# A change to a kernel

A Trainium2 kernel in raw Bass. Each change is traced through the code before it is run; then its result is given, and at the end why.

## The inputs

From the reference program:

~~~python
D_MODEL = 1024
BATCH = 1
SEQ = 512
DEPTH = 2
DEC_BATCH = 8
DEC_SEQ = 1
PAST_LEN = 4096
PAGE_SIZE = 128
MIX_W = D_MODEL
W_A = MIX_W // 2
W_B = MIX_W - W_A
H_A = 8
HD_A = W_A // H_A
H_B = 8
HD_B = W_B // H_B
CHUNK = 128
CONV_W = 4
C_RG = 8.0
D_FF = 2816
PLE_DIM = 256
IN_W = 2 * W_A + 2 * W_B
EPS = 1e-6
kernel_name = "hymba_gmlp_rglru_macaron_decoder_step"
_drawn_inputs = setup_inputs
def setup_inputs(seed: int = 0) -> dict:
    key = jax.random.key(seed)
    ks = iter(jax.random.split(key, 48))
    f32 = jnp.float32
    def nrm(shape, scale):
        return jax.random.normal(next(ks), shape, f32) * scale
    def gain(shape):
        return 1.0 + 0.05 * jax.random.normal(next(ks), shape, f32)
    x_prompt = nrm((BATCH, SEQ, D_MODEL), 1.0)
    x_sample = nrm((DEC_BATCH, DEC_SEQ, D_MODEL), 1.0)
    state_h = nrm((DEPTH, DEC_BATCH, W_B), 0.5)
    state_conv = nrm((DEPTH, DEC_BATCH, CONV_W - 1, W_B), 1.0)
    p_prompt = nrm((DEPTH, BATCH, SEQ, PLE_DIM), 1.0)
    p_sample = nrm((DEPTH, DEC_BATCH, DEC_SEQ, PLE_DIM), 1.0)
    u_a = jax.random.uniform(next(ks), (DEPTH, W_B), f32, minval=0.9, maxval=0.999)
    a0 = u_a ** (1.0 / C_RG)
    lam = jnp.log(a0) - jnp.log1p(-a0)
    return {
        "x_prompt": x_prompt, "x_sample": x_sample,
        "state_h": state_h, "state_conv": state_conv,
        "p_prompt": p_prompt, "p_sample": p_sample,
        "n_ffn1": gain((DEPTH, D_MODEL)),
        "w_ffn1_gate": nrm((DEPTH, D_MODEL, D_FF), D_MODEL ** -0.5),
        "w_ffn1_up": nrm((DEPTH, D_MODEL, D_FF), D_MODEL ** -0.5),
        "w_ffn1_down": nrm((DEPTH, D_FF, D_MODEL), D_FF ** -0.5),
        "n_mix": gain((DEPTH, D_MODEL)),
        "w_in": nrm((DEPTH, D_MODEL, IN_W), D_MODEL ** -0.5),
        "ln_v_g": gain((DEPTH, W_A)),
        "ln_v_b": nrm((DEPTH, W_A), 0.02),
        "w_s": nrm((DEPTH, H_A, CHUNK, CHUNK), CHUNK ** -0.5),
        "b_s": gain((DEPTH, H_A, CHUNK)),
        "conv_w": nrm((DEPTH, CONV_W, W_B), CONV_W ** -0.5),
        "conv_b": nrm((DEPTH, W_B), 0.02),
        "w_r": nrm((DEPTH, H_B, HD_B, HD_B), HD_B ** -0.5),
        "b_r": nrm((DEPTH, W_B), 0.02),
        "w_i": nrm((DEPTH, H_B, HD_B, HD_B), HD_B ** -0.5),
        "b_i": nrm((DEPTH, W_B), 0.02),
        "lam": lam,
        "w_out": nrm((DEPTH, MIX_W, D_MODEL), MIX_W ** -0.5),
        "n_ffn2": gain((DEPTH, D_MODEL)),
        "w_ffn2_gate": nrm((DEPTH, D_MODEL, D_FF), D_MODEL ** -0.5),
        "w_ffn2_up": nrm((DEPTH, D_MODEL, D_FF), D_MODEL ** -0.5),
        "w_ffn2_down": nrm((DEPTH, D_FF, D_MODEL), D_FF ** -0.5),
        "n_ple": gain((DEPTH, D_MODEL)),
        "w_ple_gate": nrm((DEPTH, D_MODEL, D_MODEL), D_MODEL ** -0.5),
        "w_ple_proj": nrm((DEPTH, PLE_DIM, D_MODEL), PLE_DIM ** -0.5),
        "n_final": gain((D_MODEL,)),
    }
def setup_inputs(seed=0):
    import zlib
    import numpy as np
    out = dict(_drawn_inputs(seed))
    spreads = {}
    factors = {'ln_v_b': 2.88, 'b_r': 8.0, 'b_i': 7.075, 'n_ffn2': 2.68, 'n_ple': 19.723}
    for name, (base, spread) in spreads.items():
        noise = np.random.default_rng([zlib.crc32(name.encode()), seed]).standard_normal(out[name].shape)
        drawn = base * np.exp(spread * noise) if base else spread * noise
        out[name] = __import__('jax').numpy.asarray(drawn.astype(out[name].dtype))
    for name, factor in factors.items():
        out[name] = (out[name] * factor).astype(out[name].dtype)
    return out
~~~

## The kernel

This version passes the check below. Parts that the changes do not touch are left out, as marked.

~~~python
from contextlib import ExitStack
import concourse.bass as bass
from concourse import mybir
F32 = mybir.dt.float32
F32R = mybir.dt.float32r
ALU = mybir.AluOpType
ACT = mybir.ActivationFunctionType
AX = mybir.AxisListType
P = 128
DEPTH, SEQ, NSAMP, DM, DFF, PLE = 2, 512, 8, 1024, 2816, 256
WA = WB = 512
CONV = 4
CHUNK = 128
HD = 64
TOK = SEQ + NSAMP
HALF = TOK // 2
XT = DM // P
MT = WA // P
NCH = SEQ // CHUNK
# ... lines 20 to 26 left out
V_AFTER = 3
# ... lines 28 to 45 left out
G_PP = G_F2 + FFN_UNITS
# ... lines 47 to 58 left out
V_GF = V_G + DEPTH * 4 * XT
# ... lines 60 to 62 left out
V_CW = V_BI + DEPTH * MT
# ... lines 64 to 70 left out
NS = S_CS + 3 * NSAMP
THIRDS = tuple(l * GROUPS + g + 2 for l in range(DEPTH) for g in (G_F1, G_F2))
FOURTHS = tuple(t + 1 for t in THIRDS)
# ... lines 74 to 79 stand in the diff
def down_pairs(c):
    return DOWN_PAIRS if c else 0
def tiles_of(c):
# ... lines 83 to 85 left out
SUM_AT = ({3: 0, 1: 1, 2: 2, 4: 3}, {1: 0, 3: 1, 2: 2, 4: 3})
# ... lines 87 to 107 left out
def trunk(nc, weights, x_in, p_in, vecs_in, ln_in, bs_in, ws_in, bd_in, sc_in, sh_in,
          y_out, st_out, v_out):
    ctx = ExitStack()
    with ctx:
        def sb(name, shape, dt=F32):
            return ctx.enter_context(nc.sbuf_tensor(name, shape, dt))
        def sem(name):
            return ctx.enter_context(nc.semaphore(name))
# ... lines 116 to 130 left out
        rstd_b = sb("rstd_b", [P, TOK])
# ... lines 132 to 149 left out
        rs_sum = sum2_home[:, 0:TOK]
# ... lines 151 to 159 left out
        ident = sb("ident", [P, P])
        ones = sb("ones", [P, P])
        small = sb("small", [P, 64])
# ... lines 163 to 171 left out
        XRW = TOK + CONV - 1
        xc, at = region(0, MT, TOK)
        gt, at = region(at, MT, TOK)
        proj, _ = region(0, XT, TOK)
        xr, at = region(at, 2, XRW)
        praw, _ = region(at, 2, TOK)
        vt, at = region(at, NCH + 1, WA)
# ... lines 179 to 195 left out
        vstd = small[:, 34:39]
        vrstd = small[:, 40:45]
        scratch = small[:, 48:49]
        tap = small[:, 50:50 + NSAMP]
        bst = sb("bst", [P, 5, 6])
        main = [ctx.enter_context(nc.psum_tensor(f"main{i}", [P, 2, 512], F32)) for i in range(2)]
        aux = [ctx.enter_context(nc.psum_tensor(f"aux{i}", [P, 2, 512], F32)) for i in range(2)]
        vbank = [aux[0][:, 0, :], aux[0][:, 1, :], aux[1][:, 0, :], aux[1][:, 1, :]]
# ... lines 204 to 240 left out
        unit = sem("unit")
# ... lines 242 to 252 left out
        xhi = sem("xhi")
        xlo = sem("xlo")
        x_tmp = sem("x_tmp")
        x_new = sem("x_new")
# ... lines 257 to 262 stand in the diff
        hf_s = sem("hf_s")
        hhi = sem("hhi")
        hlo = sem("hlo")
        ri = sem("ri")
# ... lines 267 to 289 left out
        pst = sem("pst")
        last_s = sem("last_s")
        last_ev = sem("last_ev")
        y_s = sem("y_s")
# ... lines 294 to 299 stand in the diff
            return ps[:, :, 0:HALF]
        def halves(ap):
            return ap.rearrange("p (a b) -> p a b", a=2)
# ... lines 303 to 307 left out
        A1, A2 = slice(0, HALF), slice(HALF, TOK)
        SIG_HI = (MIXW - 3 * HALF, 2 * MT * TOK + 2 * XRW, 3 * HALF, 4 * 3 * HALF)
        SIG_LO = (MIXW - 6 * HALF, 0, 3 * 3 * HALF, 2 * 3 * HALF)
        def sig_all(k, lo):
            at = (SIG_LO if lo else SIG_HI)[k]
            return sig[:, at:at + 3 * HALF]
        def sig_of(i, k, lo):
            at = (SIG_LO if lo else SIG_HI)[k] + (i - 1) * HALF
            return sig[:, at:at + HALF]
# ... lines 317 to 319 left out
        def u2(T_):
            at = 2 * MT * TOK - HALF if T_ % 2 == 0 else 2 * MT * TOK + CONV - 1
            return mix[:, at:at + HALF]
        p5 = mix[:, 2 * MT * TOK + XRW + CONV - 1:2 * MT * TOK + XRW + CONV - 1 + HALF]
        def p1(T_):
            at = 2 * MT * TOK + (T_ % 2) * XRW + CONV - 1 + HALF
            return mix[:, at:at + HALF]
# ... lines 327 to 347 left out
        def Z(G, T_):
            return aux[0][:, (main_slot(G) + T_) % 2, 0:HALF]
        def down_bank(G, which, c, j):
            if c < DOWN_CHUNKS:
                return main[(main_slot(G) + first_of[c + 1] - 1) % 2] if j else aux[1]
            if j == 0 or (j == XT - 1 and not which):
                return aux[1]
# ... lines 355 to 372 left out
        def add_square(eng, stat, o):
            n = stat * XT + o
            eng.wait_ge(sq_s, n + 1)
            if o == 1:
                if stat:
                    eng.wait_ge(st1, stat)
                eng.tensor_tensor(rs_sum, sq(n - 1), sq(n), ALU.add).then_inc(ssum_s, 1)
            else:
                eng.wait_ge(ssum_s, stat * SUMS + o - 1)
                eng.tensor_tensor(rs_sum, rs_sum, sq(n), ALU.add).then_inc(ssum_s, 1)
# ... lines 383 to 413 left out
        def _(pool):
            pool.memset(ident[:, :], 0.0).then_inc(const_s, 1)
            pool.memset(ones[:, :], 1.0).then_inc(const_s, 1)
            pool.memset(small[:, :], EPS).then_inc(const_s, 1)
# ... lines 418 to 488 left out
            def add(f, c, q):
                h = slice(q * KH, (q + 1) * KH)
# ... lines 491 to 493 left out
            def gates(l, which):
# ... lines 495 to 497 left out
                for c in range(len(FFN_CHUNKS)):
# ... lines 499 to 505 left out
                    for t in range(tiles_of(c)):
# ... lines 507 to 518 left out
                        if c == DOWN_CHUNKS and t == 5:
                            pool.wait_ge(unit, n + 2 * DOWN_PAIRS)
# ... lines 521 to 532 left out
            for l in range(DEPTH):
# ... lines 534 to 538 left out
                S = slice(P - 32, P)
# ... lines 540 to 546 left out
                sums(4 * l + 2)
                gates(l, 1)
                pool.wait_ge(evac, l * GROUPS + G_F2 + FFN_UNITS - XT)
                pool.dma_start(praw, p_in[l]).then_inc(p_s, 16)
                sums(4 * l + 3)
                sums(4 * l + 4)
            pool.wait_ge(rb_s, 4 * DEPTH + 1)
            pool.wait_ge(yg, Y_POOL)
            for o in range(Y_POOL):
                pool.tensor_tensor(x[:, o, 0:HALF], proj[:, o, 0:HALF], rstd_b[:, 0:HALF], ALU.mult).then_inc(y_p, 1)
        @block.tensor
        def _(pe):
            def acc(ps, s, kts, hi, lo, order=None, k_wait=None, mids=None, col0=0):
                for a, k in enumerate(order or range(kts)):
                    if k_wait is not None:
                        k_wait(a)
                    w = slice(col0 + k * P, col0 + (k + 1) * P)
                    for b, (ww, xx) in enumerate(((w_hi, hi), (w_hi, lo), (w_lo, hi))):
                        for q in range(2):
                            last = pe.matmul(ps[:, q, 0:HALF], ww[:, s, w], xx[:, k, q * HALF:(q + 1) * HALF],
                                             start=(a == 0 and b == 0), stop=(a == kts - 1 and b == 2))
                    if mids and a in mids:
                        mids[a]()
                return last
# ... lines 571 to 577 left out
                elif not (isinstance(G, int) and G < 2):
                    pe.wait_ge(evac, G - 1)
            def stat1(stat):
# ... lines 581 to 590 stand in the diff
                    for b, xx in enumerate((hi_x, lo_x)):
                        pe.matmul(ps, hi_w[:, w], xx(k), start=(start and k == 0 and b == 0),
                                  stop=False, skip_group_check=True)
                if low is not None:
                    pe.wait_ge(*low)
                for k in range(KH):
                    last = pe.matmul(ps, lo_w[:, k * P:(k + 1) * P], hi_x(k), start=False,
                                     stop=(stop and k == KH - 1), skip_group_check=True)
                return last
            def ffn(l, which, u0, g0):
                stat = 4 * l + 2 * which
                n, G, h = l * UNITS + u0, l * GROUPS + g0, l * HT + which * (HT0 + XT)
                x_hi, x_lo = xparts(l)
# ... lines 604 to 606 left out
                a11 = part(x_hi, 0, A1), part(x_lo, 0, A1)
                a12 = part(x_hi, KH, A1), part(x_lo, KH, A1)
                a22 = part(x_hi, KH, A2), part(x_lo, KH, A2)
# ... lines 610 to 616 left out
                def hidden_sum(c, i):
                    at = SUM_AT[c][i]
                    return lambda k: sum_hi(l, k)[:, at, :], lambda k: sum_lo(k)[:, at, :]
                def gate_w(T_, half):
                    w = slice(half * HB, (half + 1) * HB)
                    return w_hi[:, gate_slot(T_), w], w_lo[:, gate_slot(T_), w]
                def slot_w(slot, half):
                    w = slice(half * HB, (half + 1) * HB)
                    return w_hi[:, slot, w], w_lo[:, slot, w]
                def lead():
                    for j, k in LATE if stat else OPENING:
# ... lines 628 to 636 left out
                        w = slice(k * P, (k + 1) * P)
                        for b, (ww, xx) in enumerate(((w_hi, x_hi), (w_hi, x_lo), (w_lo, x_hi))):
                            for q in range(2):
                                last = pe.matmul(bank(G + j)[:, q, 0:HALF], ww[:, j, w],
                                                 xx[:, k, q * HALF:(q + 1) * HALF],
                                                 start=(k == 0 and b == 0), stop=(k == XT - 1 and b == 2))
                        if k == XT - 1:
# ... lines 644 to 655 stand in the diff
                    tiles = tiles_of(c)
                    if first:
                        lead()
# ... lines 659 to 699 left out
                    def P3(t):
                        pe.wait_ge(hib_s, S + t + 1)
                        product(Z(G, S + t), wx_part(S + t, 0), wx_part(S + t, 1),
                                *(hidden_sum(c - 1, 4) if down(t) else s4), False, True,
                                low=(wlo, n + 2 * t + 2)).then_inc(unit, 2)
# ... lines 705 to 725 left out
                    def down_part(j, k0, k1, wait_h=False):
                        ps = down_bank(G, which, c, j)
                        slot = j % SLOTS if last else 3 - j
                        for k in range(k0, k1):
                            if wait_h:
                                pe.wait_ge(hlo, h + k + 1)
                            at = k if last else k // 2 + KH * (k % 2)
# ... lines 733 to 740 left out
                    if not last:
# ... lines 742 to 751 left out
                        down_part(0, whole - 1, whole, True).then_inc(unit, 1)
                        down_part(1, 2, whole).then_inc(unit, 1)
                        n, G, h, S = d + 2, D + 2, h + whole, S + tiles
                    else:
# ... lines 756 to 763 left out
                        down_part(0, whole - 1, whole, True).then_inc(unit, 1)
                        down_part(1, whole - 1, whole).then_inc(unit, 1)
                        for j in range(2, XT):
# ... lines 767 to 771 left out
                            down_part(j, 0, whole).then_inc(unit, 1)
            def lru_gates(l, m):
# ... lines 774 to 780 left out
                for g in range(2):
                    for q in range(2):
                        last = pe.matmul(aux[g][:, q, 0:HALF], bd[:, g, m, :],
                                         xc[:, m, q * HALF:(q + 1) * HALF], start=True, stop=True)
                last.then_inc(ri, 1)
            for l in range(DEPTH):
                N, G0 = l * UNITS, l * GROUPS
                x_hi, x_lo = xparts(l)
                ffn(l, 0, U_F1, G_F1)
                stat = 4 * l + 1
                for m in range(MT):
# ... lines 792 to 794 left out
                    kw, mids = None, None
                    if m == 0:
                        kw = lambda a: pe.wait_ge(xlo, XT * stat + a + 1)
                        mids = {7: lambda: stat1(stat)}
                    if m == 3:
                        mids = {6: lambda: lru_gates(l, 0)}
                    acc(main[main_slot(G)], m, XT, x_hi, x_lo, k_wait=kw, mids=mids).then_inc(unit, 1)
                    if m == 1:
                        pe.wait_ge(mask_s, l + 1)
                        for t in range(MT):
                            for j in range(2):
                                last = pe.matmul(aux[0][HD * j:HD * (j + 1), 1, t * CHUNK:(t + 1) * CHUNK],
                                                 ones[:, 0:HD], ws[:, 2 * t + j, :], start=True, stop=True)
                        last.then_inc(rsum, 1)
                def output_gate(m):
# ... lines 810 to 812 left out
                    acc(main[main_slot(G)], n % SLOTS, XT, x_hi, x_lo,
                        mids={6 if m < V_AFTER - 1 else 4: lambda: lru_gates(l, m + 1)} if m < V_AFTER else None).then_inc(unit, 1)
# ... lines 815 to 819 left out
                for u in range(MT):
                    weights_in(N + U_V + u)
                    for kk in range(2):
                        k = 2 * u + kk
                        for b, (ww, xx) in enumerate(((w_hi, x_hi), (w_hi, x_lo), (w_lo, x_hi))):
                            for t in range(NCH + 1):
                                c = t * P if t < NCH else TOK - P
                                last = pe.matmul(vbank[t] if t < NCH else vs, xx[:, k, c:c + P],
                                                 ww[:, (U_V + u) % SLOTS, kk * WA:(kk + 1) * WA],
                                                 start=(k == 0 and b == 0), stop=(k == XT - 1 and b == 2))
                    last.then_inc(unit, 1)
                for m in range(V_AFTER, MT):
                    output_gate(m)
                for m in range(MT):
# ... lines 834 to 836 left out
                    acc(main[main_slot(G)], m, XT, x_hi, x_lo).then_inc(unit, 1)
# ... lines 838 to 846 left out
                    pe.matmul(aux[m % 2][:, 1, 0:NSAMP], vt[:, NCH, m * P:(m + 1) * P],
                              ident[:, P - NSAMP:P], start=True, stop=True).then_inc(sg, 1)
                n, G, par = N + U_OUT, G0 + G_OUT, main_slot(G0 + G_OUT)
                with pe.Fori(0, 2) as i:
                    for j in range(4):
# ... lines 852 to 856 left out
                        acc(main[(par + j) % 2], j, XT, *hparts(l),
                            order=Y_ORDER, k_wait=kw).then_inc(unit, 1)
                ffn(l, 1, U_F2, G_F2)
                stat = 4 * l + 3
                for u in range(4):
# ... lines 862 to 869 left out
                    for o in range(2):
                        last = acc((main if u % 2 else aux)[o if not u % 2 else (main_slot(G0 + G_PP) + o) % 2],
                                   n % SLOTS, 2, pe_hi, pe_lo, col0=2 * P * o)
                    last.then_inc(unit, 1)
# ... lines 874 to 876 left out
                for j in range(XT if l + 1 < DEPTH else XT - 1):
                    weights_in(n + j)
                    free_main(G + j)
                    acc(main[main_slot(G + j)], j % SLOTS, XT, x_hi, x_lo,
                        k_wait=(lambda a: pe.wait_ge(xlo, XT * stat + a + 1)) if j == 0 else None).then_inc(unit, 1)
# ... lines 882 to 884 left out
            for q in range(2):
                for k in range(XT):
                    w = slice(k * P, (k + 1) * P)
                    for b, (ww, xx) in enumerate(((w_hi, x_hi), (w_hi, x_lo), (w_lo, x_hi))):
                        last = pe.matmul(main[main_slot(G + XT - 1)][:, q, 0:HALF], ww[:, s, w],
                                         xx[:, k, q * HALF:(q + 1) * HALF],
                                         start=(k == 0 and b == 0), stop=(k == XT - 1 and b == 2))
                last.then_inc(last_s, 1)
            pe.wait_ge(ssum_s, SUMS * (4 * DEPTH + 1) - 1)
            for q in range(2):
# ... lines 895 to 897 left out
                pe.matmul(aux[1][:, q, 0:HALF], ones[:, :], sq(XT - 1)[:, h], start=False, stop=True).then_inc(st1, 1)
        @block.scalar
        def _(act):
            def hi(n, s, wait_used=True):
# ... lines 902 to 904 left out
                if wait_used and n >= SLOTS:
                    act.wait_ge(unit, n - (SLOTS - 1))
                c = used(n)
                act.activation(w_hi[:, s, 0:c], raw[:, s, 0:c], ACT.Copy).then_inc(whi, 1)
            def prep(stat, o):
                n = stat * XT + o
                if 0 < stat < 4 * DEPTH:
                    act.activation(xparts(stat // 4)[0][:, o, :], x[:, o, :], ACT.Copy,
                                   scale=gain(stat, o)).then_inc(xhi, 1)
# ... lines 914 to 916 left out
                if stat == 4 * DEPTH:
                    act.activation(proj[:, o, :], x[:, o, :], ACT.Copy,
                                   scale=vecs[:, V_GF + o:V_GF + o + 1]).then_inc(yg, 1)
            def x21(stat, k):
                act.wait_ge(sx_raw, 4 * (KH * ((stat // 2)) + k))
                act.activation(x21g, x[:, k, A2], ACT.Copy, scale=gain(stat, k)).then_inc(sx_t, 1)
            def sigma_hi(stat, k):
                f = (stat // 2)
                act.wait_ge(sx_raw, 4 * (KH * f + k + 1))
                act.activation(sig_all(k, False), sig_raw3, ACT.Copy).then_inc(sx_hi, 1)
                act.activation(sig4[:, 0, k, :], sig_raw(4), ACT.Copy).then_inc(sx_hi, 1)
            def gate_cut(n, T_):
                act.wait_ge(raw_in[n % SLOTS], 16 * (n // SLOTS + 1))
                act.activation(w_lo[:, gate_slot(T_), :], raw[:, n % SLOTS, :], ACT.Copy,
                               scale=-1.0).then_inc(gate_neg, 1)
                act.activation(w_hi[:, gate_slot(T_), :], raw[:, n % SLOTS, :], ACT.Copy).then_inc(gate_hi, 1)
            def hi12(n, T_):
                act.wait_ge(t12, 2 * T_ + 2)
                act.activation(w_hi[:, 3, :], tau12, ACT.Copy).then_inc(whi, 2)
            def hi34(n, T_):
                act.wait_ge(wlo, n + 1)
                act.activation(w_hi[:, 2, :], tau34, ACT.Copy).then_inc(hi34_s, 1)
            def down_hi(n, slot):
                act.wait_ge(raw_in[n % SLOTS], 16 * (n // SLOTS + 1))
                act.activation(w_hi[:, slot, :], raw[:, n % SLOTS, :], ACT.Copy).then_inc(whi, 1)
            def sums_hi(l, f, c, i):
                act.wait_ge(sh_raw, 3 * sums_of(f, c, i))
                act.activation(sum_hi(l, i), sum_raw(i), ACT.Copy).then_inc(sh_hi, 1)
            def hi_b(n, T_):
                act.wait_ge(raw_in[(n + 1) % SLOTS], 16 * ((n + 1) // SLOTS + 1))
                act.activation(wx_part(T_, 0), raw_up(n, 1), ACT.Copy).then_inc(hib_s, 1)
            def split_second(n, T_):
                act.wait_ge(unit, n - 2)
                gate_cut(n + 2, T_ + 1)
            def ahead(j, n, T_):
                if j == 1:
                    act.wait_ge(unit, n - 3)
                    gate_cut(n, T_)
            tables = [0]
            def table(func):
                if tables[0]:
                    act.wait_ge(table_s, tables[0])
                act.activation(scratch, eps, func).then_inc(table_s, 1)
# ... lines 960 to 965 stand in the diff
                act.activation(rstd_b[:, q * HALF:(q + 1) * HALF], aux[1][:, q, 0:HALF], ACT.Sqrt,
                               scale=1.0 / DM, bias=eps).then_inc(std_s, 1)
            def function(G, func, src, dst):
                act.wait_ge(evac, G + 1)
                act.activation(dst, src, func).then_inc(f_s, 1)
            def h_lead(l, G, k):
                act.wait_ge(evac, G + 2 * k + 2)
                act.activation(hparts(l)[0][:, k, :], T(2 + k), ACT.Copy).then_inc(hhi, 1)
            def ffn(l, which, u0, g0):
# ... lines 975 to 977 left out
                for c, whole in enumerate(FFN_CHUNKS):
                    first, last = c == 0, c == DOWN_CHUNKS
                    pairs, tiles = down_pairs(c), tiles_of(c)
                    if first:
                        S0 = n + 2 * LEAD
                        if stat == 0:
                            x21(stat, 0)
# ... lines 985 to 999 stand in the diff
                            x21(stat, 2)
                            sigma_hi(stat, 2)
                            x21(stat, 3)
                            root(stat)
                            ahead(1, S0, S)
                            split_second(S0, S)
                            function(G, ACT.Silu, T(0), T(1))
                            sigma_hi(stat, 3)
                            h_lead(l, G, 0)
                            function(G + 2, ACT.Silu, T(0), T(1))
                        else:
                            hi(n + AHEAD, AHEAD)
                            sigma_hi(stat, 0)
                            x21(stat, 1)
                            sigma_hi(stat, 1)
                            x21(stat, 2)
                            root(stat)
                            ahead(1, S0, S)
                            split_second(S0, S)
                            function(G, ACT.Silu, T(0), T(1))
                            sigma_hi(stat, 2)
# ... lines 1021 to 1023 left out
                            sigma_hi(stat, 3)
# ... lines 1025 to 1028 left out
                    def copy_p1(t):
# ... lines 1030 to 1032 left out
                        act.activation(p1(S + t), X(G, S + t), ACT.Copy).then_inc(p1_copy, 1)
                    def copy_u2(t):
# ... lines 1035 to 1039 left out
                        act.activation(u2(S + t), X(G, S + t), ACT.Copy).then_inc(u2_copy, 1)
                    def copy_p5(t):
# ... lines 1042 to 1044 left out
                        act.activation(p5, Z(G, S + t), ACT.Copy).then_inc(p5_copy, 1)
                    def gate(t):
# ... lines 1047 to 1049 left out
                        elif last:
# ... lines 1051 to 1056 left out
                    def h_hi(t):
# ... lines 1058 to 1061 left out
                        act.activation(hparts(l)[0][:, k, :], T(2 + (S + t) % 2), ACT.Copy).then_inc(hhi, 1)
# ... lines 1063 to 1068 left out
                    if first:
                        act.wait_ge(unit, n)
# ... lines 1071 to 1080 left out
                    else:
                        act.wait_ge(unit, n - 1)
                        hi12(n, S)
                        hi_b(n, S)
                        act.wait_ge(unit, n)
# ... lines 1086 to 1106 left out
                    for g in range(1, tiles - 1):
                        act.wait_ge(unit, n + 2 * g)
# ... lines 1109 to 1150 left out
            def lru_sigmoids(l, m):
                c = l * MT + m
                act.wait_ge(ri, c + 1)
                act.activation(halves(T(m)), pair(aux[0]), ACT.Sigmoid, bias=vec(V_BR, l, m)).then_inc(ri_ev, 1)
                if m >= 2:
                    act.wait_ge(ix_s, c - 1)
                act.activation(halves(sq(m)), pair(aux[1]), ACT.Sigmoid, bias=vec(V_BI, l, m)).then_inc(ri_ev, 1)
            def cut_y(l, a, src, k):
                act.wait_ge(hf_s, products_of(l, l * HT + HT0) + a + 1)
                act.activation(hparts(l)[0][:, k, :], src, ACT.Copy).then_inc(hhi, 1)
# ... lines 1161 to 1165 left out
            for o in range(XT):
# ... lines 1167 to 1170 left out
                act.activation(parts[0][0][:, o, :], x[:, o, :], ACT.Copy, scale=gain(0, o)).then_inc(xhi, 1)
                if o == 0:
                    act.wait_ge(raw_first, 16)
                    act.activation(w_hi[:, 0, 0:HB], raw[:, 0, 0:HB], ACT.Copy).then_inc(whi_first, 1)
                    act.wait_ge(raw_in[0], 16)
                    act.activation(w_hi[:, 0, HB:], raw[:, 0, HB:], ACT.Copy).then_inc(whi, 1)
# ... lines 1177 to 1184 left out
            for l in range(DEPTH):
# ... lines 1186 to 1188 left out
                for m in range(MT):
# ... lines 1190 to 1193 left out
                    act.activation(xc[:, m, 0:SEQ], xr[:, m % 2, 0:SEQ], ACT.Identity, bias=vec(V_CB, l, m),
                                   scale=vecs[:, V_CW + c * CONV:V_CW + c * CONV + 1]).then_inc(ca_s, 1)
# ... lines 1196 to 1205 left out
                for m in range(MT):
# ... lines 1207 to 1210 left out
                    act.activation(T(m), T(m), ACT.Exp, scale=lam8[:, 0, c:c + 1]).then_inc(la, 1)
                hi(N + U_V + AHEAD, (U_V + AHEAD) % SLOTS)
                for m in range(MT):
                    act.wait_ge(lw, 3 * (l * MT + m + 1))
                    act.activation(lru[m], lru[m], ACT.Sqrt).then_inc(lr, 1)
# ... lines 1216 to 1218 left out
                act.wait_ge(unit, N + U_V + MT)
                vs = main[main_slot(G0 + G_GT + V_AFTER) ^ 1][:, 0, :]
                for t in range(NCH + 1):
                    act.activation(vt[:, t, :], vbank[t] if t < NCH else vs, ACT.Gelu_apprx_tanh,
                                   scale=rstd_t[:, t:t + 1]).then_inc(v_ev, 1)
# ... lines 1224 to 1226 left out
                act.activation(vstd, mv[:, :, 1], ACT.Sqrt, bias=eps).then_inc(va, 1)
# ... lines 1228 to 1237 left out
                table(ACT.Sqrt)
                for o in range(XT):
# ... lines 1240 to 1244 left out
                    if o == KH + 1:
                        sigma_hi(4 * l + 2, 0)
                        x21(4 * l + 2, 1)
                ffn(l, 1, U_F2, G_F2)
                for u in range(4):
                    hi(N + U_PP + u + AHEAD, (u + AHEAD) % 4)
                    if u % 2 == 0:
                        act.wait_ge(unit, N + U_PP + u + 1)
                        for o in range(2):
                            act.activation(halves(proj[:, 2 * u + o, :]), pair(aux[o]), ACT.Copy).then_inc(pp_ev, 1)
# ... lines 1255 to 1263 left out
                if l + 1 < DEPTH:
                    table(ACT.Sqrt)
                    x21(4 * l + 4, 0)
            act.wait_ge(ssum_s, SUMS * 4 * DEPTH + XT - 3)
            for q in range(2):
                h = slice(q * HALF, (q + 1) * HALF)
# ... lines 1270 to 1276 left out
            act.activation(proj[:, XT - 1, :], x[:, XT - 1, :], ACT.Copy,
                           scale=vecs[:, V_GF + XT - 1:V_GF + XT]).then_inc(yg, 1)
        @block.vector
        def _(dve):
# ... lines 1281 to 1286 left out
            def x_lo(stat, o):
                dve.wait_ge(xhi, stat * XT + o + 1)
                hi_, lo_ = xparts(stat // 4)
                dve.scalar_tensor_tensor(lo_[:, o, :], x[:, o, :], gain(stat, o), hi_[:, o, :],
# ... lines 1291 to 1298 stand in the diff
                dve.wait_ge(hhi, count)
                hi_, lo_ = hparts(l)
                dve.tensor_tensor(lo_[:, bass.ds(k, 1), :], tmp[:, 3:4, :], hi_[:, bass.ds(k, 1), :],
                                  ALU.subtract).then_inc(hlo, 1)
            def softplus(part):
# ... lines 1304 to 1311 left out
                if part == 1:
                    dve.wait_ge(lama, 1)
                    lam(dve.tensor_scalar(lt[:, 0, :], lt[:, 1, :], 2.0, None, ALU.add))
                    lam(dve.reciprocal(lt[:, 2, :], lt[:, 0, :]))
# ... lines 1316 to 1328 left out
            def sums_raw(f, c, i):
                at = 3 * sums_of(f, c, i) - 3
# ... lines 1331 to 1339 left out
                dve.tensor_tensor(to[:, 0:2, :], v[:, 0:4:3, :] if c == 0 else v[:, 1:3, :],
                                  v[:, a + 1:a + 2, :].broadcast_to([P, 2, HALF]), ALU.subtract).then_inc(sh_raw, 1)
            def sums_raw2(f, c, i):
                at = 3 * sums_of(f, c, i) - 3
# ... lines 1344 to 1346 left out
                dve.wait_ge(sh_raw, at + 1)
                dve.scalar_tensor_tensor(to[:, 2, :], v[:, a, :], -1.0, to[:, SUM_AT[c][1], :],
                                         ALU.mult, ALU.subtract).then_inc(sh_raw, 1)
                dve.wait_ge(sh_raw, at + 2)
# ... lines 1351 to 1359 left out
            def sigma(stat, k):
                at = KH * ((stat // 2)) + k
                dve.wait_ge(sx_t, at + 1)
                if at:
                    dve.wait_ge(sx_lo, 2 * at)
# ... lines 1365 to 1368 left out
                dve.wait_ge(sx_raw, 4 * at + 1)
                dve.scalar_tensor_tensor(sig_raw(2), x[:, k, A1], neg_gain(stat, k), sig_raw(1),
                                         ALU.mult, ALU.subtract).then_inc(sx_raw, 1)
                dve.wait_ge(sx_raw, 4 * at + 3)
                dve.scalar_tensor_tensor(sig_raw(4), x[:, k + KH, A1], neg_gain(stat, k + KH), sig_raw(2),
                                         ALU.mult, ALU.subtract).then_inc(sx_raw, 1)
            def sigma_lo(stat, k):
                at = KH * ((stat // 2)) + k
                dve.wait_ge(sx_hi, 2 * at + 1)
                dve.tensor_tensor(sig_all(k, True), sig_raw3, sig_all(k, False), ALU.subtract).then_inc(sx_lo, 1)
                dve.wait_ge(sx_hi, 2 * at + 2)
# ... lines 1380 to 1415 left out
            def ffn(l, which, u0, g0):
# ... lines 1417 to 1419 left out
                R = [rstd_b[:, A1], rstd_b[:, A2]]
                for c, whole in enumerate(FFN_CHUNKS):
                    first, last = c == 0, c == DOWN_CHUNKS
                    pairs, tiles = down_pairs(c), tiles_of(c)
                    if first:
                        def gate_out(k, n=n, G=G):
                            dve.wait_ge(unit, n + 2 * k + 1)
                            dve.tensor_tensor(halves(T(0)), pair(bank(G + 2 * k)), halves(rstd_b[:, :]),
                                              ALU.mult).then_inc(evac, 1)
                        def hidden_out(k, n=n, G=G, fs=fs):
                            dve.wait_ge(unit, n + 2 * k + 2)
                            dve.wait_ge(f_s, fs + k + 1)
                            dve.tensor_tensor(halves(T(2 + k)), pair(bank(G + 2 * k + 1)), halves(T(1)),
                                              ALU.mult).then_inc(evac, 1)
                        def hidden_lo(k, h=h):
                            dve.wait_ge(hhi, h + k + 1)
                            hi_, lo_ = hparts(l)
# ... lines 1437 to 1444 stand in the diff
                            hidden_out(0)
                            sigma_lo(stat, 1)
                            sigma(stat, 2)
                            tau1(S0, S)
                            sigma_lo(stat, 2)
                            sigma(stat, 3)
                            tau2(S0, S)
                            sigma_lo(stat, 3)
                        elif which:
# ... lines 1454 to 1457 left out
                            rstd(stat)
# ... lines 1459 to 1463 left out
                            tau1(S0, S)
                            tau2(S0, S)
                        else:
# ... lines 1467 to 1470 left out
                            rstd(stat)
# ... lines 1472 to 1477 left out
                            tau1(S0, S)
                            tau2(S0, S)
# ... lines 1480 to 1521 left out
                    def c12(t):
                        dve.wait_ge(unit, n + 2 * t + 2)
# ... lines 1524 to 1560 left out
                    def down_out(j):
                        dve.wait_ge(unit, d + j + 1)
                        free(2 + j)
                        dve.scalar_tensor_tensor(halves(T(2 + j)), pair(down_bank(G, which, c, j)), 0.5,
                                                 halves(rstd_b[:, :]), ALU.mult, ALU.mult).then_inc(evac, 1)
# ... lines 1566 to 1711 left out
            for l in range(DEPTH):
# ... lines 1713 to 1731 left out
                for m in range(V_AFTER):
                    dve.wait_ge(unit, N + gate_unit(m) + 1)
# ... lines 1734 to 1781 left out
                for m in range(V_AFTER, MT):
                    dve.wait_ge(unit, N + gate_unit(m) + 1)
# ... lines 1784 to 1789 left out
                for m in range(MT):
                    c = l * MT + m
                    dve.wait_ge(unit, N + U_U + m + 1)
# ... lines 1793 to 1796 left out
                    dve.scalar_tensor_tensor(T(2)[:, 0:SEQ].rearrange("p (n i) -> p n i", n=NCH),
                                             aux[m % 2][:, 0, :].rearrange("p (n i) -> p n i", n=NCH), vec(V_LG, l, m),
                                             bs[:, m:m + 1, :].broadcast_to([P, NCH, CHUNK]),
                                             ALU.mult, ALU.add).then_inc(sg_ev, 1)
                    step(dve.tensor_scalar(T(2)[:, SEQ:TOK], aux[m % 2][:, 1, 0:NSAMP], vec(V_LG, l, m),
# ... lines 1802 to 1812 left out
                for o in range(XT):
                    dve.wait_ge(unit, N + U_OUT + o + 1)
                    dve.tensor_tensor(halves(x[:, o, :]), pair(main[main_slot(G0 + G_OUT + o)]),
                                      halves(x[:, o, :]), ALU.add).then_inc(evac, 1)
                    lo(N + U_OUT + o + AHEAD, (o + AHEAD) % 4)
                    x_lo(4 * l + 2, o)
# ... lines 1819 to 1825 left out
                for u in range(4):
                    dve.wait_ge(unit, N + U_PP + u + 1)
                    for o in range(2 if u % 2 else 0):
                        dve.tensor_copy(halves(proj[:, 2 * u + o, :]),
                                        pair(main[(main_slot(G0 + G_PP) + o) % 2])).then_inc(evac, 1)
                    lo(N + U_PP + u + AHEAD, (u + AHEAD) % SLOTS)
                rstd(4 * l + 3)
                dve.wait_ge(pp_ev, 4 * (l + 1))
                for o in range(XT if l + 1 < DEPTH else XT - 1):
                    dve.wait_ge(unit, N + U_PG + o + 1)
                    scaled(T(0), main_slot(G0 + G_PG + o), evac)
                    if o and l + 1 < DEPTH:
                        x_lo(4 * l + 4, o - 1)
# ... lines 1839 to 1844 left out
                if l + 1 < DEPTH:
                    lo(N + UNITS + 2, 2)
                    x_lo(4 * l + 4, XT - 1)
                    sigma(4 * l + 4, 0)
            o = XT - 1
            H = [slice(q * HALF, (q + 1) * HALF) for q in range(2)]
            for q in range(2):
                dve.wait_ge(last_s, q + 1)
                dve.tensor_tensor(T(0)[:, H[q]], main[main_slot(DEPTH * GROUPS - 1)][:, q, 0:HALF],
                                  rstd_b[:, H[q]], ALU.mult).then_inc(last_ev, 1)
                dve.wait_ge(f_s, DEPTH * FS + q)
                dve.tensor_tensor(T(2)[:, H[q]], T(1)[:, H[q]], proj[:, o, H[q]], ALU.mult).then_inc(x_tmp, 1)
                dve.wait_ge(x_tmp, DEPTH * XT + q)
                dve.tensor_tensor(x[:, o, H[q]], x[:, o, H[q]], T(2)[:, H[q]], ALU.add).then_inc(x_new, 1)
            for q in range(2):
                dve.wait_ge(std_s, 4 * DEPTH + 1 + q)
                dve.reciprocal(rstd_b[:, H[q]], rstd_b[:, H[q]]).then_inc(rb_s, 1)
            dve.wait_ge(rb_s, 4 * DEPTH + 2)
            dve.wait_ge(yg, XT)
            def scale_out(q, o0, o1):
                by = rstd_b[:, H[q]].rearrange("p (a b) -> p a b", a=1).broadcast_to([P, o1 - o0, HALF])
                dve.tensor_tensor(x[:, o0:o1, H[q]], proj[:, o0:o1, H[q]], by, ALU.mult).then_inc(y_s, 1)
            scale_out(0, 3, 4)
            scale_out(0, 4, 6)
# ... lines 1869 to 1871 left out
def weight_stream(w):
    import numpy as np
    out = np.zeros((TOTAL, P, UNIT), np.float32)
    at = 0
    def put(block):
        nonlocal at
        out[at, :, :block.shape[1]] = block
        at += 1
# ... lines 1880 to 1893 left out
    for l in range(DEPTH):
# ... lines 1895 to 1909 left out
        for u in range(XT // 2):
            pair = [columns(w["w_ple_proj"][l], 2 * u + o, 0, PLE // P) for o in range(2)]
            put(np.concatenate(pair, 1))
        for o in range(XT):
            put(columns(w["w_ple_gate"][l], o, 0, XT))
    assert at == TOTAL
    return out
def kernel(**inputs):
# ... lines 1918 to 1923 left out
    def tokens(prompt, sample, tiles):
        rows = np.concatenate([prompt, sample], 0)
        return np.ascontiguousarray(rows.T.reshape(tiles, P, TOK).transpose(1, 0, 2))
# ... lines 1927 to 1966 left out
~~~

## The check

Each version is built for the chip and then run in the instruction-level simulator with its race detector on. The run must end, and the outputs must be finite and agree with the reference within bounds. A version can fail by a data race, a semaphore race, a deadlock, NaN or inf, wrong values, a read of memory that it has not written, or a refusal by the build. The simulator fills memory that was never written with NaN and refuses most reads of bytes that still belong to an earlier tile.

## Change 1, to the kernel above

~~~diff
--- before.py
+++ after.py
@@ -74,6 +74,7 @@
 LEAD = 2
 KH = XT // 2
 HB = KH * P
+TB = HALF // 4
 DOWN_PAIRS = KH - 1
 DOWN_CHUNKS = sum(t == XT for t in FFN_CHUNKS)
 TILES = HT0 - LEAD + DOWN_CHUNKS * DOWN_PAIRS
@@ -257,6 +258,9 @@
         st1 = sem("st1")
         std_s = sem("std_s")
         rb_s = sem("rb_s")
+        rcol_s = sem("rcol_s")
+        rwide_s = sem("rwide_s")
+        rcopy_s = sem("rcopy_s")
         rt_s = sem("rt_s")
         table_s = sem("table_s")
         f_s = sem("f_s")
@@ -294,6 +298,14 @@
         y_p = sem("y_p")
         yg = sem("yg")
         out_s = sem("out_s")
+        def tokens(b):
+            return slice(b * TB, (b + 1) * TB)
+        def stat_col(b, n=1):
+            return aux[1][0:TB, 0, 2 * P + TB + b:2 * P + TB + b + n]
+        def rcol(b, n=1):
+            return small[0:TB, 4 + b:4 + b + n]
+        def wide(q):
+            return aux[1][:, q, 0:HALF]
         def bank(g):
             return aux[0] if g in THIRDS else aux[1] if g in FOURTHS else main[main_slot(g)]
         def pair(ps):
@@ -581,10 +593,20 @@
                 if stat == 0:
                     pe.wait_ge(const_s, 6)
                 pe.wait_ge(ssum_s, SUMS * (stat + 1))
+                if stat == 0:
+                    for b in range(8):
+                        last = pe.matmul(stat_col(b), rs_sum[:, tokens(b)], ones[:, 0:1], start=True, stop=True)
+                    last.then_inc(st1, 1)
+                    return
                 for q in range(2):
                     last = pe.matmul(aux[1][:, q, 0:HALF], ones[:, :], rs_sum[:, q * HALF:(q + 1) * HALF],
                                      start=True, stop=True)
                 last.then_inc(st1, 1)
+            def widen(q):
+                for b in range(4 * q, 4 * q + 4):
+                    last = pe.matmul(wide(q)[:, tokens(b - 4 * q)], rcol(b).broadcast_to([TB, P]), ident[0:TB, 0:TB],
+                                     start=True, stop=True)
+                return last
             def product(ps, hi_w, lo_w, hi_x, lo_x, start, stop, low=None):
                 for k in range(KH):
                     w = slice(k * P, (k + 1) * P)
@@ -644,12 +666,18 @@
                             last.then_inc(unit, 1)
                         if stat and (j, k) == (0, XT - 1):
                             stat1(stat)
-                    if stat == 0:
-                        stat1(stat)
+                    def root_wide():
+                        pe.wait_ge(rcol_s, 1)
+                        widen(0)
+                        widen(1).then_inc(rwide_s, 1)
                     weights_in(n + 2)
-                    acc(bank(G + 2), 2, XT, x_hi, x_lo).then_inc(unit, 1)
+                    acc(bank(G + 2), 2, XT, x_hi, x_lo,
+                        mids={} if stat else {0: lambda: stat1(stat), 1: root_wide}).then_inc(unit, 1)
                     weights_in(n + 3)
-                    pe.wait_ge(std_s, stat + 1)
+                    if stat:
+                        pe.wait_ge(std_s, stat + 1)
+                    else:
+                        pe.wait_ge(rcopy_s, 1)
                     acc(bank(G + 3), 3, XT, x_hi, x_lo).then_inc(unit, 1)
                 for c, whole in enumerate(FFN_CHUNKS):
                     first, last = c == 0, c == DOWN_CHUNKS
@@ -960,6 +988,12 @@
                 tables[0] += 1
             def root(stat):
                 act.wait_ge(st1, stat + 1)
+                if stat == 0:
+                    act.activation(rcol(0, 8), stat_col(0, 8), ACT.Sqrt, scale=1.0 / DM,
+                                   bias=small[0:TB, 0:1]).then_inc(std_s, 1)
+                    act.wait_ge(rwide_s, 1)
+                    act.activation(halves(rstd_b[:, :]), pair(aux[1]), ACT.Copy).then_inc(rcopy_s, 1)
+                    return
                 act.activation(halves(rstd_b[:, :]), pair(aux[1]), ACT.Sqrt, scale=1.0 / DM, bias=eps).then_inc(std_s, 1)
             def final_root(q):
                 act.wait_ge(st1, 4 * DEPTH + 1 + q)
@@ -985,15 +1019,15 @@
                             root(stat)
                             sigma_hi(stat, 0)
                             x21(stat, 1)
-                            ahead(1, S0, S)
                             function(G, ACT.Silu, T(0), T(1))
-                            split_second(S0, S)
                             sigma_hi(stat, 1)
                             x21(stat, 2)
+                            ahead(1, S0, S)
                             sigma_hi(stat, 2)
                             x21(stat, 3)
+                            split_second(S0, S)
+                            sigma_hi(stat, 3)
                             h_lead(l, G, 0)
-                            sigma_hi(stat, 3)
                         elif which:
                             hi(n + AHEAD, AHEAD)
                             sigma_hi(stat, 1)
@@ -1291,8 +1325,11 @@
                                          ALU.mult, ALU.subtract).then_inc(xlo, 1)
             def rstd(stat):
                 dve.wait_ge(std_s, stat + 1)
+                if stat == 0:
+                    dve.reciprocal(rcol(0, 8), rcol(0, 8)).then_inc(rcol_s, 1)
+                    return
                 dve.reciprocal(rstd_b[:, :], rstd_b[:, :]).then_inc(rb_s, 1)
-                dve.wait_ge(rb_s, stat + 1)
+                dve.wait_ge(rb_s, stat)
             def scaled(dst, g, sem_):
                 dve.tensor_tensor(halves(dst), pair(main[g]), halves(rstd_b[:, :]), ALU.mult).then_inc(sem_, 1)
             def split_lo(l, count, k):
@@ -1437,8 +1474,9 @@
                             dve.tensor_tensor(lo_[:, k, :], T(2 + k), hi_[:, k, :], ALU.subtract).then_inc(hlo, 1)
                         S0 = n + 2 * LEAD
                         if stat == 0:
+                            rstd(stat)
                             sigma(stat, 0)
-                            rstd(stat)
+                            dve.wait_ge(rcopy_s, 1)
                             gate_out(0)
                             sigma_lo(stat, 0)
                             sigma(stat, 1)
~~~

### Trace

**Step 1, inventory by hunk.**
- Constants: `TB = HALF // 4`, which is 260 // 4 = 65.
- Semaphores: `rcol_s`, `rwide_s` and `rcopy_s` are new.
- Helpers: `tokens(b)`; `stat_col` = `aux[1][0:65, 0, 321+b]`; `rcol` = `small[0:65, 4+b]`; `wide(q)` = `aux[1][:, q, 0:260]`.
- PE `stat1`: for stat 0, eight matmuls into `stat_col`, then `st1` +1. `widen` is new.
- PE `lead`: for stat 0, `stat1` and `root_wide` move inside the `acc` of `bank(G + 2)`. The `bank(G + 3)` wait becomes `rcopy_s` 1.
- ACT `root(0)`: Sqrt into `rcol`, wait `rwide_s`, Copy of aux[1] into `rstd_b`, `rcopy_s` +1.
- ACT `ffn`, stat 0: `ahead`, `split_second` and `sigma_hi(stat, 3)` are reordered.
- DVE `rstd`: stat 0 takes a reciprocal in `rcol`, gives `rcol_s` +1 and returns. Other stats wait `rb_s` at `stat`.
- DVE `ffn`, stat 0: `rstd` comes before `sigma(stat, 0)`, then a wait on `rcopy_s` 1.

**Step 2, shapes and values.** The first new matmul has stationary `rs_sum[:, 0:65]` [128, 65] and moving `ones[:, 0:1]` [128, 1], so the output is [65, 1]. The last, b = 7, takes tokens 455 to 519 and writes column 328 of a 512-column bank. Token t of block b lands in partition t.
`widen` for b = 5 has q = 1, columns 65 to 129, stationary `rcol(5).broadcast_to([65, 128])` and moving `ident[0:65, 0:65]`. Output [m, j] is the sum over k of rcol[k]·I[k, j], which is rcol[j] for every m. That is the root reciprocal of token 5·65 + j, placed at 260 + 65 + j once copied. The layout is right. The stationary operand has step 0 in its free dimension; the Trainium skill states no rule refusing it.

**Step 3, accumulate bits.** Do the eight `start=True` matmuls in one bank damage one another? Each clears only bits, by the Trainium skill's page on PSUM, and each group is a single matmul with `stop=True`, so nothing accumulates later. The open group of `bank(G + 2)` is in aux[0], because G+2 is in `THIRDS`. It is a different bank and is undisturbed.

**Step 4, PSUM ordering in aux[1].** The PE writes `stat_col` in bank 0, and ACT reads it after `act.wait_ge(st1, stat + 1)`. ACT gives `std_s` 1, the DVE waits for it and gives `rcol_s` 1, and the PE waits `rcol_s` 1 before `widen(0)`. The bank's second write is therefore behind ACT's read. ACT's Copy waits `rwide_s` 1, which rides on the last widen matmul, and matmuls complete in order. `bank(G + 3)` is aux[1], in `FOURTHS`, and its `acc` comes after `pe.wait_ge(rcopy_s, 1)`, incremented by that Copy. No collision is left there.

**Step 5, SBUF ordering.** `rcol` is written by ACT, rewritten in place by the DVE after `std_s` 1, and read by the PE after `rcol_s` 1. The memset of `small` on Pool counts in `const_s`, for which the PE waits at 6 before the matmuls that ACT waits on. Whether `ident`'s diagonal is within those 6 stands in left-out lines, as does any other owner of `small` columns 4 to 11. `rstd_b` is first read by `gate_out(0)`, after the DVE's `rcopy_s` 1.
`rs_sum` is rewritten for stat 1 after `st1` ≥ 1, and `st1` is given by the eighth matmul.

**Step 6, can the opening lock up?** On the PE, `weights_in(n + 2)` now stands before `stat1`. Could its weights come only after ACT's `root(0)`? ACT's stat-0 branch has `x21`, `root`, `sigma_hi` and so on, with no `hi(...)` in it, and the DVE's branch shows no `lo(...)` either. Units 2 and 3 must be cut in the prologue, before `root`.
Then ACT does `x21(0)` with `sx_raw` ≥ 0, and `root` waits `st1`. The DVE waits `std_s` 1, gives `rcol_s`, and does `sigma(0)` with `sx_t` 1, already given. The PE widens, ACT copies, and the DVE passes `rcopy_s`. This chain has no cycle.

**Step 7, ACT's reordering.** After `root`, `sigma_hi(0)` needs `sx_raw` 4 from `sigma(0)`, which holds. `function(G, ...)` needs `evac` from `gate_out(0)`, which needs `rcopy_s` and the `unit` of the first lead group, given before it. `sigma_hi(1)` needs `sx_raw` 8 from `sigma(1)`, which needs `sx_t` 2 and `sx_lo` 2. `x21(1)` precedes it, and `sigma_lo(0)` uses the finished `sigma_hi(0)`. `ahead` comes before `sigma_hi(2)`; `sigma(2)` precedes `tau1` on the DVE, so ACT's wait for 12 is met. `split_second` comes before `sigma_hi(3)`, and `sigma(3)` is issued before `tau2`. The printed lines hold no cycle.

**Step 8, the count of `rb_s`.** Which increments existed? In the kernel before the change, `rstd` gave one for each stat. The printed calls are `rstd(stat)` in both `ffn` calls of each layer (stats 0, 2, 4, 6) and `rstd(4 * l + 3)` (3, 7). Stats 1 and 5 are in left-out lines, but the old `dve.wait_ge(rb_s, stat + 1)` at stats 2 and 6 needs their increments. Stats 0 to 7 make 8. The tail loop `for q in range(2)` adds 2, giving 10, which is exactly what `dve.wait_ge(rb_s, 4 * DEPTH + 2)` asks.

After the change, stat 0 returns before the `rb_s` increment, and ACT's Copy increments `rcopy_s` instead. The run is: stat 1 raises `rb_s` to 1 and waits 1; stat 4 raises it to 4 and waits 4; stat 7 raises it to 7 and waits 7. The inner wait was lowered to match. The tail then gives 8 at q = 0 and 9 at q = 1.

**Step 9, who waits in the tail.** No hunk touches the two final waits. Pool's `pool.wait_ge(rb_s, 4 * DEPTH + 1)` asks 9. It used to pass after the first half's reciprocal and is now met only by the second, late but safe. The DVE's `dve.wait_ge(rb_s, 4 * DEPTH + 2)` asks 10, and the value stops at 9. Could anything else still raise it? The two tail reciprocals are already issued ahead of this wait on the same queue, and the DVE itself is what is blocked. Every increment the old count accounts for is used: an extra hidden one would have made the old waits looser than the exact 1, 2, ..., 10 they follow. Nothing printed supplies a tenth.

The DVE therefore never reaches `scale_out`, `y_s` is never raised by it, and the output stores depending on it never go.

**Step 10, weighing.** The new PSUM and SBUF exchanges close by `rcol_s`, `rwide_s` and `rcopy_s`. The open points are left-out lines (the `const_s` count, columns 4 to 11 of `small`, other waiters on `rb_s`). A left-out wait on `rb_s` at the old values would also pass late or block rather than race. The certain fault on every schedule is the DVE's wait for 10 on a semaphore that ends at 9. The forecast is a hang at the end of the kernel, before the final scaling.

Verdict before the run: it deadlocks (chance of passing: 4 in 100).

### Result

The version deadlocked.

~~~text
DeadlockException: Deadlock detected!
simulate(): machine quiescent with 5 timeline(s) still parked — deadlock:
  The program has branches, so an instruction said to be still to come may never run.
  Core 0: DVE is stuck at I-26306 (EventSemaphore, just before kernel.py:1904): rb_s (Sem167) is 9 and must be >= 10. Everything found on this core that adds to it has run; DVE I-26304 (Reciprocal, kernel.py:1899) is the last in program order.
  Core 0: PE is stuck at I-26322 (EventSemaphore, just after kernel.py:926): barrier_Pool_Activation_PE_DVE_SP_release (Sem97) is 0 and must be >= 1. PL I-26329 (EventSemaphore) would add 4, but comes 1 instruction after I-26328, where PL is stuck.
  Core 0: ACT is stuck at I-26320 (EventSemaphore, just after kernel.py:1311): barrier_Pool_Activation_PE_DVE_SP_release (Sem97) is 0 and must be >= 1. PL I-26329 (EventSemaphore) would add 4, but comes 1 instruction after I-26328, where PL is stuck.
  Core 0: SP is stuck at I-115 (DMACopy, kernel.py:423): y_s (Sem204) is 0 and must be >= 1. DVE I-26307 (TensorTensor, kernel.py:1904) would add 1, but comes 1 instruction after I-26306, where DVE is stuck; 6 more instructions would add to it.
  Core 0: PL is stuck at I-26328 (EventSemaphore, just after kernel.py:568): barrier_Pool_Activation_PE_DVE_SP_gather (Sem96) is 2 and must be >= 4. SP I-26325 (Drain, just after kernel.py:423) would add 1, but comes 8 instructions after I-115, where SP is stuck; 1 more instruction would add to it.
~~~

## Trying a fix

Steps 8 and 9 found this: the message has `rb_s` at 9 against DVE's 10 at kernel.py:1904, the reciprocal at 1899 being the last increment. Both tail waits must drop by one: DVE's to `4 * DEPTH + 1`, Pool's, the same slip, to `4 * DEPTH`.

~~~diff
--- before.py
+++ after.py
@@ -563,5 +563,5 @@
                 sums(4 * l + 3)
                 sums(4 * l + 4)
-            pool.wait_ge(rb_s, 4 * DEPTH + 1)
+            pool.wait_ge(rb_s, 4 * DEPTH)
             pool.wait_ge(yg, Y_POOL)
             for o in range(Y_POOL):
@@ -1898,5 +1898,5 @@
                 dve.wait_ge(std_s, 4 * DEPTH + 1 + q)
                 dve.reciprocal(rstd_b[:, H[q]], rstd_b[:, H[q]]).then_inc(rb_s, 1)
-            dve.wait_ge(rb_s, 4 * DEPTH + 2)
+            dve.wait_ge(rb_s, 4 * DEPTH + 1)
             dve.wait_ge(yg, XT)
             def scale_out(q, o0, o1):
~~~

Stats 1 to 7 give 7, and the two tail reciprocals bring `rb_s` to 8 and 9. Pool then waits for the first half, the only one it reads, and the DVE for both, as before the change. The run had already passed the opening and both layers. The remaining risk is an error that the blocked tail hid, such as wrong values from the stat 0 root or a left-out wait; it is small. Chance of passing: 92 in 100.

The patched version passed the check.

The run confirms the cause: with both tail waits lowered the kernel ends and its values agree, so the rest of the change holds in the simulator; the patched version was not run on a chip. The patch cures the fault and gives up nothing of the change. The Pool edit is not needed to end the hang, and no run tested it alone; it lets the Pool start after the first half again. No other printed wait on `rb_s` needs mending.

## Why change 1 failed

The rule comes from the code: a wait for a count passes only when the increments that have run add up to it, so an increment taken out early lowers the count at every later wait. Before the change, `rstd` gave `rb_s` its increment at stat 0 as well, and this made the tail's absolute counts exact. The change lowered only the wait inside `rstd`. A chip would hang too (not run): no instruction supplies the missing increment.

The trace in hindsight. Steps 8 and 9 decided it, and both hold: step 8 counted the increments before and after the change, and step 9 found the wait that asks for one too many. Step 9's view of the Pool wait as late but safe is borne out: the Pool parked only at the closing barrier.

Step 6 rested on a guess about left-out lines, that units 2 and 3 are cut in the prologue; reaching the tail shows that the opening does not lock up in the simulator. Step 5 left `const_s` and columns 4 to 11 of `small` open. The first run ended before any output comparison; the patched version passed, so neither is at fault in the check, and the values of the new stat 0 root are within bounds.

To carry over. When a change takes one increment off a semaphore that counts cumulatively through the kernel, recount every absolute wait on it to the end, including those on other engines, not only the wait beside the edited increment.
